# A change to a kernel

A Trainium2 kernel in raw Bass. Each change is traced through the code before it is run; then its result is given, and at the end why.

## The inputs

From the reference program:

~~~python
D_MODEL = 2048
BATCH = 1
SEQ = 128
DEPTH = 2
DEC_BATCH = 1
DEC_SEQ = 512
PAST_LEN = 128
GRID_W = 64
HEAD_DIM = 128
ATT_HEADS = 8
ATT_KV_HEADS = 2
ATT_WIDTH = ATT_HEADS * HEAD_DIM
KV_WIDTH = ATT_KV_HEADS * HEAD_DIM
CONV_WIDTH = D_MODEL // 4
GLA_HEADS = 4
GLA_DK = 64
GLA_DV = 128
GLA_KW = GLA_HEADS * GLA_DK
GLA_VW = GLA_HEADS * GLA_DV
GLA_RANK = 16
GLA_TAU = 16.0
GLA_CHUNK = 64
Q_BLOCK = 128
ROPE_THETA = 10000.0
EPS = 1e-6
MIX_WIDTH = ATT_WIDTH + CONV_WIDTH + GLA_VW
PROJ_SIZES = (ATT_WIDTH, KV_WIDTH, KV_WIDTH, ATT_WIDTH,
              CONV_WIDTH, CONV_WIDTH, CONV_WIDTH, CONV_WIDTH,
              GLA_KW, GLA_KW, GLA_VW, GLA_VW, 2 * GLA_RANK)
SPLIT_POINTS = tuple(int(s) for s in np.cumsum(PROJ_SIZES)[:-1])
IN_WIDTH = sum(PROJ_SIZES)
kernel_name = "hybrid_diffusion_prefix_trunk_step"
_drawn_inputs = setup_inputs
def setup_inputs(seed: int = 0) -> dict:
    key = jax.random.key(seed)
    ks = jax.random.split(key, 20)
    f32 = jnp.float32
    nrm = lambda k, s: jax.random.normal(k, s, f32)
    return {
        "x_prompt": nrm(ks[0], (BATCH, SEQ, D_MODEL)),
        "x_sample": nrm(ks[1], (DEC_BATCH, DEC_SEQ, D_MODEL)),
        "cache_k": nrm(ks[2], (DEC_BATCH, DEPTH, PAST_LEN, ATT_KV_HEADS, HEAD_DIM)),
        "cache_v": nrm(ks[3], (DEC_BATCH, DEPTH, PAST_LEN, ATT_KV_HEADS, HEAD_DIM)),
        "state_gla": 0.5 * nrm(ks[4], (DEC_BATCH, DEPTH, 2, GLA_HEADS, GLA_DK, GLA_DV)),
        "c": nrm(ks[5], (DEC_BATCH, D_MODEL)),
        "c_ctx": nrm(ks[6], (D_MODEL,)),
        "w_mod": 0.5 * nrm(ks[7], (DEPTH, D_MODEL, 3 * D_MODEL)) * D_MODEL ** -0.5,
        "b_mod": 0.01 * nrm(ks[8], (DEPTH, 3 * D_MODEL)),
        "norm_w": 1.0 + 0.02 * nrm(ks[9], (DEPTH, D_MODEL)),
        "w_in": nrm(ks[10], (DEPTH, D_MODEL, IN_WIDTH)) * D_MODEL ** -0.5,
        "q_norm_w": 1.0 + 0.02 * nrm(ks[11], (DEPTH, HEAD_DIM)),
        "k_norm_w": 1.0 + 0.02 * nrm(ks[12], (DEPTH, HEAD_DIM)),
        "conv_w": nrm(ks[13], (DEPTH, 3, CONV_WIDTH)) * 3 ** -0.5,
        "gla_a_up": nrm(ks[14], (DEPTH, 2, GLA_RANK, GLA_KW)) * GLA_RANK ** -0.5,
        "gla_a_bias": 0.1 * nrm(ks[15], (DEPTH, 2, GLA_KW)),
        "gla_norm_w": 1.0 + 0.02 * nrm(ks[16], (DEPTH, GLA_DV)),
        "w_out": nrm(ks[17], (DEPTH, MIX_WIDTH, D_MODEL)) * MIX_WIDTH ** -0.5,
        "final_norm_w": 1.0 + 0.02 * nrm(ks[18], (D_MODEL,)),
    }
def setup_inputs(seed=0):
    import zlib
    import numpy as np
    out = dict(_drawn_inputs(seed))
    spreads = {}
    factors = {'cache_k': 8.0,
     'cache_v': 8.0,
     'state_gla': 8.0,
     'q_norm_w': 8.0,
     'k_norm_w': 8.516,
     'gla_norm_w': 8.0,
     'final_norm_w': 8.019}
    for name, (base, spread) in spreads.items():
        noise = np.random.default_rng([zlib.crc32(name.encode()), seed]).standard_normal(out[name].shape)
        drawn = base * np.exp(spread * noise) if base else spread * noise
        out[name] = __import__('jax').numpy.asarray(drawn.astype(out[name].dtype))
    for name, factor in factors.items():
        out[name] = (out[name] * factor).astype(out[name].dtype)
    return out
~~~

## The kernel

This version passes the check below. Parts that the changes do not touch are left out, as marked.

~~~python
from contextlib import ExitStack
import numpy as np
import concourse.bass as bass
from concourse import mybir
F32 = mybir.dt.float32
F32R = mybir.dt.float32r
ALU = mybir.AluOpType
ACT = mybir.ActivationFunctionType
AX = mybir.AxisListType
P = 128
SEQ, DEC, PAST = 128, 512, 128
TOK = DEC + SEQ
TT = TOK // P
DEPTH = 2
D = 2048
KT = D // P
HD = 128
HEADS, KVH = 8, 2
GROUP = HEADS // KVH
KEYS = DEC + PAST
CH = 64
NCH = TOK // CH
DEC_CH = DEC // CH
GLA_H, DK, DV, RANK = 4, 64, 128, 16
PAIRS = GLA_H // 2
TAU = 16.0
GRID_W = 64
EPS = 1e-6
ATT_W, KV_W, CONV_W, GKW, GVW = HEADS * HD, KVH * HD, D // 4, GLA_H * DK, GLA_H * DV
CONV_T = CONV_W // P
SIZES = [ATT_W, KV_W, KV_W, ATT_W, CONV_W, CONV_W, CONV_W, CONV_W, GKW, GKW, GVW, GVW]
T_AQ, T_AK, T_AV, T_AG, T_CH, T_CB, T_CC, T_CG, T_GQ, T_GK, T_GV, T_GG, T_LR = [
    int(x) // P for x in np.cumsum([0] + SIZES)]
RUNS = [(T_AQ, (T_AG - T_AQ) // 2, False), (T_GQ, (T_GG - T_GQ) // 2, False), (T_AG, (T_CH - T_AG) // 2, True),
        (T_GG, (T_LR - T_GG) // 2, True)]
RUN_PAIRS = sum(n for _, n, _ in RUNS)
IN_PAIRS = RUN_PAIRS + HEADS
FENCES = 4
OUT_PAIRS = KT // 2
HALF_K = KT // 2
assert HEADS == HALF_K
MOD_T = 3 * KT
MOD_N = 512
MOD_CHUNKS = 3 * D // MOD_N
MOD_STEP = MOD_T // RUN_PAIRS
FILL = KT // PAIRS
LR_W = 2 * RANK
R_BMOD, R_NORM, R_Q, R_K = 0, MOD_T, MOD_T + KT, MOD_T + KT + 1
R_CONV = R_K + 1
R_ABIAS = R_CONV + 3 * CONV_T
R_GNORM = R_ABIAS + 2 * PAIRS
ROWS = R_GNORM + 1
HALF = TOK // 2
AT = 512 - HALF
CLAMP = 40.0 * TAU
STATES = DEC_CH + 1 + SEQ // CH + 1
def state_at(z, chunk):
    if chunk < DEC_CH:
        return chunk if z == 0 else DEC_CH - 1 - chunk
    n = chunk - DEC_CH
    return DEC_CH + 1 + (n if z == 0 else SEQ // CH - 1 - n)
STEPS = [(n, DEC_CH - 1 - n) for n in range(DEC_CH - 1)] + [(DEC_CH + n, NCH - 1 - n) for n in range(SEQ // CH)]
NAMES = """gla_lr_in x_part0 x_part1 rows_in x_in consts_in rows_turned vecs_ready head_ready embed_turned x_taken x_squared
# ... lines 64 to 74 left out
SEED = 1
SEEDED = """x_acc x_part0 x_part1 conv_out wmod_used0 wmod_used1 wmod_used2 wmod_used3 split0 split1 mod_half mod_acc
# ... lines 77 to 79 left out
def backbone(nc, io):
    with ExitStack() as ctx:
        def sb(name, shape, dtype=F32, stack=ctx):
            return stack.enter_context(nc.sbuf_tensor(name, shape, dtype))
        s = {name: ctx.enter_context(nc.semaphore(name)) for name in NAMES}
        proj_dram = nc.dram_tensor("proj_scratch", [T_LR + 1, P, TOK], F32)
        x_dram = nc.dram_tensor("x_scratch", [P, KT, TOK], F32)
# ... lines 87 to 90 left out
        vecs = sb("vecs", [P, DEPTH, ROWS])
# ... lines 92 to 94 left out
        mod_raw = sb("mod_raw", [P, DEPTH, MOD_T, 2])
        mod = sb("mod", [P, MOD_T, 2])
# ... lines 97 to 104 left out
        r_a = sb("r_a", [P, TOK])
        r_b = sb("r_b", [P, TOK])
        with ExitStack() as proj_space:
            def ps_(name, shape, dtype=F32, stack=proj_space):
                return sb(name, shape, dtype, stack)
# ... lines 110 to 112 left out
                def mx(name, shape, dtype=F32, stack=mixers):
                    return sb(name, shape, dtype, stack)
# ... lines 115 to 158 left out
        psP = [ctx.enter_context(nc.psum_tensor(f"psP{i}", [P, 1024], F32)) for i in range(2)]
        psT = ctx.enter_context(nc.psum_tensor("psT", [P, 1024], F32))
        psO = ctx.enter_context(nc.psum_tensor("psO", [P, 1024], F32))
        FIRST, SECOND = IN_PAIRS, IN_PAIRS + OUT_PAIRS
        per_layer = IN_PAIRS + 2 * OUT_PAIRS
        block = ctx.enter_context(nc.Block())
        def fence(eng, n):
            eng.drain().then_inc(s["phase_over"], 1)
            eng.wait_ge(s["phase_over"], 4 * n)
        @block.sync
        def _(sp):
# ... lines 170 to 187 left out
            def weight_pair(w, first, i, occ):
                for slot in range(2):
                    sp.wait_ge(s[f"split{slot}"], occ + i + SEED)
                    sp.dma_start(raw[slot][:], w[:, :, bass.ds((i * 2 + slot) * P + first * P, P)])\
                        .then_inc(s[f"raw_in{slot}"], 16)
# ... lines 193 to 197 left out
                    sp.dma_start(wmod[q][:], wm[:, q * KT // 4:(q + 1) * KT // 4, bass.ds(i * MOD_N, MOD_N)])\
                        .then_inc(s[f"wmod_in{q}"], 16)
            def mod_weights(l, u):
                nxt = io["w_mod"][l + 1].rearrange("(k p) n -> p k n", p=P)
                for hf, used in enumerate(("mod_half", "mod_acc")):
                    sp.wait_ge(s[used], u + l * RUN_PAIRS + SEED)
                    sp.dma_start(mraw[hf][:], nxt[:, hf * KT // 2:(hf + 1) * KT // 2, bass.ds(u * MOD_STEP * P, MOD_STEP * P)])\
                        .then_inc(s[f"mraw_in{hf}"], 16)
            for l in range(DEPTH):
                occ = l * per_layer
                w_in = io["w_in"][l].rearrange("(k p) n -> p k n", p=P)
                if l > 0:
                    weight_pair(w_in, 0, 0, occ)
                sp.wait_ge(s["phase_over"], 4 * (FENCES * l + 1))
                sp.dma_start(x_dram[:], xf[:]).then_inc(s["x_saved"], 16)
                if l + 1 < DEPTH:
                    mod_weights(l, 0)
                before = 0
                for run, (first, pairs, _) in enumerate(RUNS):
                    with sp.Fori(int(run == 0), pairs) as i:
                        weight_pair(w_in, first, i, occ + before)
                        if l + 1 < DEPTH:
                            mod_weights(l, i + before)
                    before += pairs
                sp.wait_ge(s["split0"], occ + RUN_PAIRS + SEED)
                sp.dma_start(raw[0][:, :, 0:LR_W], w_in[:, :, T_LR * P:T_LR * P + LR_W]).then_inc(s["lr_in"], 16)
                sp.wait_ge(s["phase_over"], 4 * (FENCES * l + 2))
# ... lines 225 to 248 left out
                def half_weights(half, j, i, base):
                    sp.wait_ge(s[f"split{j % 2}"], occ + base + i + SEED)
                    sp.dma_start(raw[j % 2][:, 0:HALF_K, :], w_out[:, half * HALF_K:(half + 1) * HALF_K,
                                                                   bass.ds(i * (2 * P) + j % 2 * P, P)])\
                        .then_inc(s[f"raw_in{j % 2}"], 16)
                def old_x(j, i):
                    sp.dma_start(old[j % 2][:], x_dram[:, bass.ds(i * 2 + j % 2, 1), :].rearrange("p a t -> p (a t)"))\
                        .then_inc(s[f"old_in{j % 2}"], 16)
                def conv_in(j):
                    sp.wait_ge(s["conv_out"], 2 * (j + l * CONV_T) + SEED)
                    for m, first in enumerate((T_CH, T_CB, T_CC)):
                        sp.dma_start(cin[:, m, :], proj_dram[j + first]).then_inc(s["conv_in"], 16)
                def fill_in(j):
                    if j >= 2:
                        half_weights(0, j, j // 2, FIRST)
                    sp.wait_ge(s[f"x_part{j % 2}"], 16 * (l * OUT_PAIRS + j // 2) + SEED)
                    old_x(j, j // 2)
# ... lines 266 to 320 left out
        def _(pe):
            def spread(out, lhsT, rhs, start=True, stop=True):
                pe.matmul(out[:, 0:512], lhsT, rhs[:, 0:512], start=start, stop=stop)
                return pe.matmul(out[:, 512:TOK], lhsT, rhs[:, 512:TOK], start=start, stop=stop)
# ... lines 325 to 373 left out
            def pair(i, occ, operand=None, done=0):
                for slot in range(2):
                    pe.wait_ge(s[f"split{slot}"], i + occ + 1 + SEED)
                    pe.wait_ge(s[f"taken{slot}"], i + occ + SEED)
                    project(slot, operand if slot == 0 else None, done).then_inc(s[f"tile_done{slot}"], 1)
            def project_quarter(slot, quarter, n):
# ... lines 380 to 389 left out
                if quarter == 3:
                    mm.then_inc(s[f"tile_done{slot}"], 1)
            def half_tile(j, out, n, done, waits=None):
                slot, at = j % 2, j // 2 % 2 * HALF_K
                pe.wait_ge(s[f"split{slot}"], n + 1 + SEED)
                pe.wait_ge(s[done[0]], done[1])
                for k in range(HALF_K):
                    if waits is not None and k % 2 == 0:
                        pe.wait_ge(s["mix_split"], waits + k + 2)
                    for w, x in ((high, operand_high), (high, operand_low), (low, operand_high)):
                        for half in range(2):
                            mm = pe.matmul(out[:, AT + half * HALF:AT + (half + 1) * HALF], w[slot][:, at + k, :],
                                           x[:, k, half * HALF:(half + 1) * HALF],
                                           start=(k == 0 and w is high and x is operand_high),
                                           stop=(k == HALF_K - 1 and w is low))
                mm.then_inc(s[f"tile_done{slot}"], 1)
            def mod_sums(l, u):
                pe.wait_ge(s["mod_acc"], u + l * RUN_PAIRS + 1 + SEED)
                pe.wait_ge(s["mod_taken"], u + l * RUN_PAIRS + MOD_CHUNKS // 2 + SEED)
                for n in range(MOD_STEP):
                    for v in range(2):
                        mm = pe.matmul(psT[:, 2 * n + v:2 * n + v + 1], macc[:, v, n * P:(n + 1) * P],
                                       ones[:, 0:1], start=True, stop=True)
                mm.then_inc(s["mod_summed"], 1)
            for l in range(DEPTH):
                occ = l * per_layer
                fence(pe, FENCES * l + 1)
                spread(psO, ones[:], sq_sum).then_inc(s["stat_summed"], 1)
                pair(0, occ, "x_split", KT * l)
                if l + 1 < DEPTH:
                    mod_sums(l, 0)
                before = 0
                for run, (first, pairs, _) in enumerate(RUNS):
                    with pe.Fori(int(run == 0), pairs) as i:
                        pair(i, occ + before)
                        if l + 1 < DEPTH:
                            mod_sums(l, i + before)
                    before += pairs
                pe.wait_ge(s["lr_split"], 2 * l + 2)
                pe.wait_ge(s["taken0"], occ + RUN_PAIRS + SEED)
                project(0).then_inc(s["lr_done"], 1)
                fence(pe, FENCES * l + 2)
                with pe.Fori(0, KVH) as g:
# ... lines 433 to 435 left out
                    pe.wait_ge(s["gated"], hd0 + SEED)
                    spread(psO, ones[:], ksq).then_inc(s["k_stat"], 1)
                    pe.wait_ge(s["k_normed"], kv + 1 + SEED)
                    pe.matmul(psO[:, 0:DEC], rotate[:], kn[:, 0:DEC], start=True, stop=True).then_inc(s["k_rot"], 1)
                    pe.wait_ge(s["v_in"], kv * 16 + 16)
                    pe.wait_ge(s["ck_in"], kv * 16 + 16)
# ... lines 442 to 450 left out
                        def score(i):
                            pe.wait_ge(s["probs_made"], hd * TT + i + SEED)
                            if i < TT - 1:
                                q = qr[:, i * P:(i + 1) * P]
                                pe.matmul(psP[1][:, 0:512], q, keys[:, 0:512], start=True, stop=True)
                                mm = pe.matmul(psP[1][:, 512:KEYS], q, keys[:, 512:KEYS], start=True, stop=True)
                            else:
                                mm = pe.matmul(psP[1][:, 0:SEQ], qw[:, DEC:TOK], keys[:, KEYS:KEYS + SEQ],
                                               start=True, stop=True)
                            mm.then_inc(s["scored"], 1)
                        def turn(i):
                            pe.wait_ge(s["probs_scaled"], hd * TT + i + 1)
                            pe.wait_ge(s["pt_copied"], hd * TT + i + SEED)
                            for j in range(KEYS // P if i < TT - 1 else 1):
                                mm = pe.transpose(psT[:, j * P:(j + 1) * P], probs[i % 2][:, j * P:(j + 1) * P], ident[:])
                            mm.then_inc(s["prob_turned"], 1)
# ... lines 467 to 495 left out
                with pe.Fori(0, PAIRS) as pr:
                    gp = pr + l * PAIRS
                    def fill(*tiles):
                        for f in tiles:
                            n = pr * (FILL // 2) + (f // 2 + occ + FIRST)
                            half_tile(f, psO, n, (f"taken{1 - f % 2}", n + f % 2 + SEED), l * KT if f == 0 else None)
                    fill(0, 1)
                    pe.wait_ge(s["gla_lr_in"], gp * 16 * 3 + 16 * 3)
                    pe.wait_ge(s["g_out"], gp * 2 + SEED)
                    for z in range(2):
                        spread(psP[z], aup[:, z, :], lr).then_inc(s["g_logit"], 1)
                    pe.wait_ge(s["gla_in"], gp * 16 * 6 + 16 * 6)
                    for hh in range(2):
                        pe.wait_ge(s["g_tok"], gp * 4 + hh + SEED)
                        for i in range(TT):
                            mm = pe.transpose(psT[:, i * P:(i + 1) * P], gv[:, hh, i * P:(i + 1) * P], ident[:])
# ... lines 512 to 524 left out
                                               start=True, stop=True)
                        mm.then_inc(s["g_att"], 1)
                    pe.wait_ge(s["g_hat"], gp * 4 + 4)
                    for z in range(2):
                        pe.wait_ge(s["g_tok"], gp * 4 + 2 + z + SEED)
                        for i in range(TT):
                            mm = pe.transpose(psT[:, i * P:(i + 1) * P], gm[:, z, i * P:(i + 1) * P], ident[:])
                        mm.then_inc(s["g_turned"], 1)
                    pe.wait_ge(s["g_tok"], gp * 4 + 4 + SEED)
                    pe.wait_ge(s["g_masked"], gp * TT + TT)
                    for n, (fwd, bwd) in enumerate(STEPS):
# ... lines 536 to 581 left out
        def _(act):
# ... lines 583 to 595 left out
            with act.Fori(0, MOD_CHUNKS // 2) as i:
# ... lines 597 to 601 left out
                act.activation(mod_raw[:, 0, bass.ds(i * (2 * MOD_N // P), 2 * MOD_N // P), :].rearrange("p a b -> p (a b)"),
                               psO[:, 0:4 * MOD_N // P], ACT.Copy).then_inc(s["mod_taken"], 1)
            def ln_exp(src, tmp, out, ready, n, ln_sem, exp_sem):
                act.wait_ge(s[ready], n + (SEED if ready in SEEDED else 0))
                act.activation(tmp, src, ACT.Ln).then_inc(s[ln_sem], 1)
                act.wait_ge(s[ln_sem], n)
                act.activation(out, tmp, ACT.Exp, scale=-0.5).then_inc(s[exp_sem], 1)
            for l in range(DEPTH):
                occ = l * per_layer
                fence(act, FENCES * l + 1)
                ln_exp(r_a[:], rstd[:], r_b[:], "stat_var", l + 1, "stat_ln", "stat_exp")
                act.wait_ge(s["mod_ready"], l + 1)
                with act.Fori(0, KT // 2) as i:
                    for slot in range(2):
                        act.wait_ge(s[f"scaled{slot}"], i + l * KT // 2 + 1)
# ... lines 617 to 626 left out
                for run, (first, pairs, gate) in enumerate(RUNS):
                    with act.Fori(0, pairs) as i:
                        for slot in range(2):
                            act.wait_ge(s[f"stored{slot}"], i * 16 + (before + l * IN_PAIRS) * 16 + SEED)
                            act.wait_ge(s[f"tile_done{slot}"], i + occ + before + 1 + SEED)
                            act.activation(stage[slot][:], psP[slot][:, AT:AT + TOK], ACT.Silu if gate else ACT.Copy)\
                                .then_inc(s[f"taken{slot}"], 1)
                            act.wait_ge(s[f"taken{slot}"], i + occ + before + 1 + SEED)
                            act.dma_start(proj_dram[bass.ds(i * 2 + (slot + first), 1)].rearrange("a p t -> p (a t)"),
                                          stage[slot][:]).then_inc(s[f"stored{slot}"], 16)
                        if l + 1 < DEPTH:
                            act.wait_ge(s["mod_summed"], i + before + l * RUN_PAIRS + 1 + SEED)
                            act.activation(mod_raw[:, l + 1, bass.ds((i + before) * MOD_STEP, MOD_STEP), :].rearrange("p a b -> p (a b)"),
                                           psT[:, 0:2 * MOD_STEP], ACT.Copy).then_inc(s["mod_taken"], 1)
                    before += pairs
                for slot in range(2):
                    act.wait_ge(s[f"stored{slot}"], 16 * (IN_PAIRS * l + RUN_PAIRS) + SEED)
                act.wait_ge(s["lr_done"], l + 1)
                act.activation(stage[0][0:LR_W, :], psP[0][0:LR_W, AT:AT + TOK], ACT.Copy).then_inc(s["lr_taken"], 1)
                act.wait_ge(s["lr_taken"], l + 1)
                act.dma_start(proj_dram[T_LR, 0:LR_W, :], stage[0][0:LR_W, :]).then_inc(s["lr_stored"], 16)
# ... lines 648 to 676 left out
                        def prob(i):
                            width = KEYS if i < TT - 1 else SEQ
                            act.wait_ge(s["nm_ready"], hd * TT + i + 1)
                            act.wait_ge(s["prob_turned"], hd * TT + max(i - 1, 0) + SEED)
                            act.activation(probs[i % 2][:, 0:width], psP[1][:, 0:width], ACT.Exp,
                                           bias=nm[:, i:i + 1], scale=qs[:, i:i + 1], accum_out=sums[:, i:i + 1])\
                                .then_inc(s["probs_made"], 1)
                        def take(i):
                            act.wait_ge(s["prob_turned"], hd * TT + i + 1 + SEED)
                            if i < TT - 1:
                                act.activation(probs_t[:, :, i * P:(i + 1) * P],
                                               psT[:, 0:KEYS].rearrange("p (a b) -> p a b", b=P), ACT.Copy)\
                                    .then_inc(s["pt_copied"], 1)
                            else:
                                act.activation(probs_p[:], psT[:, 0:P], ACT.Copy).then_inc(s["pt_copied"], 1)
                        def take_tile(slot):
                            n = g * GROUP + h
                            act.wait_ge(s[f"stored{slot}"], n * 16 + (RUN_PAIRS + l * IN_PAIRS) * 16 + SEED)
                            act.wait_ge(s[f"tile_done{slot}"], n + occ + RUN_PAIRS + 1 + SEED)
                            act.activation(stage[slot][:], psP[0][:, AT:AT + TOK], ACT.Copy).then_inc(s[f"taken{slot}"], 1)
                            act.wait_ge(s[f"taken{slot}"], n + occ + RUN_PAIRS + 1 + SEED)
                            act.dma_start(proj_dram[bass.ds(n * 2 + (slot + T_CH), 1)].rearrange("a p t -> p (a t)"),
                                          stage[slot][:]).then_inc(s[f"stored{slot}"], 16)
# ... lines 700 to 718 left out
                    def keep_sum(f):
                        act.wait_ge(s[f"taken{f % 2}"], pr * (FILL // 2) + (f // 2 + occ + FIRST + 1 + SEED))
                        act.dma_start(x_dram[:, bass.ds(pr * FILL + f, 1), :].rearrange("p a t -> p (a t)"), old[f % 2][:])\
                            .then_inc(s[f"x_part{f % 2}"], 16)
# ... lines 723 to 782 left out
        def _(dve):
# ... lines 784 to 793 left out
            def refine(out, v, r0, tmp, exp_sem, n, step_sem, base, scale=None):
                dve.wait_ge(s[exp_sem], n)
                dve.scalar_tensor_tensor(tmp, r0, -0.5, r0, ALU.mult, ALU.mult).then_inc(s[step_sem], 1)
                dve.wait_ge(s[step_sem], base + 1)
                dve.tensor_tensor(tmp, tmp, v, ALU.mult).then_inc(s[step_sem], 1)
                dve.wait_ge(s[step_sem], base + 2)
                return dve.scalar_tensor_tensor(out, tmp, 1.5, r0, ALU.add, ALU.mult)
            def split(slot, i, occ, whole):
                dve.wait_ge(s[f"raw_in{slot}"], (i + occ) * 16 + 16)
                dve.wait_ge(s[f"tile_done{slot}"], i + occ + SEED)
                dve.tensor_copy(high[slot][:], raw[slot][:]).then_inc(s[f"high{slot}"], 1)
                dve.wait_ge(s[f"high{slot}"], i + whole + 1)
                dve.tensor_tensor(low[slot][:], raw[slot][:], high[slot][:].bitcast(F32), ALU.subtract)\
                    .then_inc(s[f"split{slot}"], 1)
            def split_quarter(slot, quarter, n, quarters):
                if quarter == 0:
                    dve.wait_ge(s[f"raw_in{slot}"], n * 16 + 16)
                    dve.wait_ge(s[f"tile_done{slot}"], n + SEED)
                part = slice(quarter * KT // 4, (quarter + 1) * KT // 4)
                dve.tensor_copy(high[slot][:, part], raw[slot][:, part]).then_inc(s[f"high_quarter{slot}"], 1)
                dve.wait_ge(s[f"high_quarter{slot}"], quarters * 4 + quarter + 1)
                m = dve.tensor_tensor(low[slot][:, part], raw[slot][:, part], high[slot][:, part].bitcast(F32), ALU.subtract)
                if quarter == 3:
                    m.then_inc(s[f"split{slot}"], 1)
            def split_half(j, n, whole):
                slot, part = j % 2, slice(j // 2 % 2 * HALF_K, (j // 2 % 2 + 1) * HALF_K)
                dve.wait_ge(s[f"raw_in{slot}"], n * 16 + 16)
                dve.wait_ge(s[f"tile_done{slot}"], n - 1 + SEED)
                dve.tensor_copy(high[slot][:, part], raw[slot][:, 0:HALF_K]).then_inc(s[f"high{slot}"], 1)
                dve.wait_ge(s[f"high{slot}"], whole + 1)
                dve.tensor_tensor(low[slot][:, part], raw[slot][:, 0:HALF_K], high[slot][:, part].bitcast(F32),
                                  ALU.subtract).then_inc(s[f"split{slot}"], 1)
            def mix_low(at):
                with dve.Fori(0, HALF_K) as k:
                    dve.wait_ge(s["mix_high"], k + (at + 1))
                    dve.tensor_tensor(operand_low[:, bass.ds(k, 1), :], xf[:, bass.ds(k + at % KT, 1), :],
                                      operand_high[:, bass.ds(k, 1), :].bitcast(F32), ALU.subtract)\
                        .then_inc(s["mix_split"], 1)
            def add_product(dst, product, j, tile, n, loaded):
                slot = j % 2
                dve.wait_ge(s[f"tile_done{slot}"], n + 1 + SEED)
                dve.wait_ge(s[f"old_in{slot}"], loaded * 16 + 16)
                for v, part in ((0, slice(0, DEC)), (1, slice(DEC, TOK))):
                    m = dve.scalar_tensor_tensor(dst(part), product[:, AT:AT + TOK][:, part],
                                                 mod[:, bass.ds(tile + 2 * KT, 1), v:v + 1].rearrange("p a b -> p (a b)"),
                                                 old[slot][:, part], ALU.mult, ALU.add)
                m.then_inc(s[f"taken{slot}"], 1)
            def mod_tiles(u):
                dve.wait_ge(s["mod_summed"], u + SEED)
                for n in range(KT):
                    hf, k = n // (KT // 2), n % (KT // 2)
                    if k == 0:
                        dve.wait_ge(s[f"mraw_in{hf}"], u * 16 + 16)
                    for v in range(2):
                        c = cond[:, n, v:v + 1]
                        if n == 0:
                            m = dve.tensor_scalar(macc[:, v, :], mraw[hf][:, k, :], c, None, ALU.mult)
                        else:
                            if v == 0:
                                dve.wait_ge(s["mod_step0"], u * (KT - 1) + n + SEED)
                            elif n == KT // 2:
                                dve.wait_ge(s["mod_half"], u + 1 + SEED)
                            else:
                                dve.wait_ge(s["mod_step1"], u * (KT - 2) + (n if n < KT // 2 else n - 1) + SEED)
                            m = dve.scalar_tensor_tensor(macc[:, v, :], mraw[hf][:, k, :], c,
                                                         macc[:, v, :], ALU.mult, ALU.add)
                        if v == 0 and n < KT - 1:
                            m.then_inc(s["mod_step0"], 1)
                        elif v == 1 and n == KT // 2 - 1:
                            m.then_inc(s["mod_half"], 1)
                        elif v == 1 and n == KT - 1:
                            m.then_inc(s["mod_acc"], 1)
                        elif v == 1:
                            m.then_inc(s["mod_step1"], 1)
            for l in range(DEPTH):
# ... lines 869 to 871 left out
                fence(dve, FENCES * l + 1)
                dve.wait_ge(s["mod_taken"], MOD_CHUNKS // 2 + l * RUN_PAIRS + SEED)
                dve.wait_ge(s["vecs_ready"], DEPTH)
                dve.tensor_tensor(mod[:], mod_raw[:, l], vecs[:, l, R_BMOD:R_BMOD + MOD_T].unsqueeze(2)
                                  .to_broadcast([P, MOD_T, 2]), ALU.add).then_inc(s["mod_added"], 1)
                dve.wait_ge(s["mod_added"], l + 1)
                dve.scalar_tensor_tensor(mod_a[:], mod[:, KT:2 * KT, :], 1.0, vecs[:, l, R_NORM:R_NORM + KT].unsqueeze(2)
                                         .to_broadcast([P, KT, 2]), ALU.add, ALU.mult).then_inc(s["mod_ready"], 1)
                dve.wait_ge(s["stat_summed"], l + 1)
                dve.tensor_scalar(r_a[:], psO[:, 0:TOK], 1.0 / D, EPS, ALU.mult, ALU.add).then_inc(s["stat_var"], 1)
                refine(rstd[:], r_a[:], r_b[:], sq_sum[:], "stat_exp", l + 1, "stat_rs", 3 * l)\
                    .then_inc(s["stat_rs"], 1)
# ... lines 884 to 893 left out
                                          x_high[:, bass.ds(i * 2 + slot, 1), :].rearrange("p a b -> p (a b)").bitcast(F32),
                                          ALU.subtract).then_inc(s["x_split"], 1)
                split(1, 0, occ, whole)
                if l + 1 < DEPTH:
                    mod_tiles(l * RUN_PAIRS)
                before = 0
                for run, (first, pairs, _) in enumerate(RUNS):
                    with dve.Fori(int(run == 0), pairs) as i:
                        for slot in range(2):
                            split(slot, i, occ + before, whole + before)
                        if l + 1 < DEPTH:
                            mod_tiles(i + (before + l * RUN_PAIRS))
                    before += pairs
                dve.wait_ge(s["lr_in"], 16 * (l + 1))
                dve.wait_ge(s["tile_done0"], occ + RUN_PAIRS + SEED)
                dve.tensor_copy(high[0][:, :, 0:LR_W], raw[0][:, :, 0:LR_W]).then_inc(s["lr_split"], 1)
                dve.wait_ge(s["lr_split"], 2 * l + 1)
# ... lines 911 to 917 left out
                with dve.Fori(0, KVH) as g:
                    kv = g + l * KVH
                    hd0 = g * GROUP + l * HEADS
                    dve.wait_ge(s["k_stat"], kv + 1 + SEED)
                    dve.tensor_scalar(r_a[:], psO[:, 0:TOK], 1.0 / HD, EPS, ALU.mult, ALU.add).then_inc(s["k_var"], 1)
                    refine(rstd[:], r_a[:], r_b[:], ksq[:], "k_exp", kv + 1, "k_n", kv * 3).then_inc(s["k_n"], 1)
                    dve.wait_ge(s["k_n"], kv * 3 + 3)
# ... lines 925 to 934 left out
                    with dve.Fori(0, GROUP) as h:
# ... lines 936 to 953 left out
                        def row_max(i):
                            width = KEYS if i < TT - 1 else SEQ
                            dve.wait_ge(s["scored"], hd * TT + i + 1)
                            dve.tensor_reduce(mx_[:, i:i + 1], psP[1][:, 0:width], AX.X, ALU.max)\
                                .then_inc(s["max_step"], 1)
                            dve.wait_ge(s["max_step"], hd * TT + i + 1)
                            dve.tensor_scalar(nm[:, i:i + 1], mx_[:, i:i + 1], qs[:, i:i + 1], -1.0, ALU.mult, ALU.mult)\
                                .then_inc(s["nm_ready"], 1)
                        def scale_probs(i):
                            width = KEYS if i < TT - 1 else SEQ
                            dve.wait_ge(s["probs_made"], hd * TT + i + 1 + SEED)
                            dve.reciprocal(inv[:, i:i + 1], sums[:, i:i + 1]).then_inc(s["inv_ready"], 1)
                            dve.wait_ge(s["inv_ready"], hd * TT + i + 1)
                            dve.tensor_scalar(probs[i % 2][:, 0:width], probs[i % 2][:, 0:width], inv[:, i:i + 1], None,
                                              ALU.mult).then_inc(s["probs_scaled"], 1)
# ... lines 969 to 978 left out
                        dve.tensor_tensor(xf[:, bass.ds(g * GROUP + h, 1), :].rearrange("p a b -> p (a b)"),
                                          psO[:, 0:TOK], ag[:], ALU.mult).then_inc(s["gated"], 1)
                fence(dve, FENCES * l + 3)
                dve.memset(aup[:], 0.0).then_inc(s["aup_clear"], 1)
                mix_low(l * KT)
                with dve.Fori(0, PAIRS) as pr:
                    gp = pr + l * PAIRS
                    def split_fill(*tiles):
                        for f in tiles:
                            i = pr * (FILL // 2) + f // 2
                            split_half(f, i + (occ + FIRST), i + (whole + RUN_PAIRS))
                    def add_fill(f):
                        i = pr * (FILL // 2) + f // 2
                        add_product(lambda part: old[f % 2][:, part], psO, f, pr * FILL + f, i + (occ + FIRST),
                                    i + l * KT)
                    split_fill(1)
                    add_fill(0)
                    split_fill(2)
                    add_fill(1)
                    dve.wait_ge(s["g_z"], gp * 2 + 2)
                    dve.tensor_scalar(gm[:], gz[:], 0.0, None, ALU.min).then_inc(s["g_min"], 1)
                    dve.wait_ge(s["g_min"], gp + 1)
                    dve.scalar_tensor_tensor(gz[:].rearrange("p a b -> p (a b)"), gm[:].rearrange("p a b -> p (a b)"), 2.0,
# ... lines 1002 to 1070 left out
                                m.then_inc(s["g_state"], 1)
                    split_fill(7)
                    add_fill(5)
                    for hh in range(2):
                        n = gp * 2 + hh
                        dve.wait_ge(s["g_ostat"], n + 1)
                        dve.tensor_scalar(r_a[:], psT[:, 0:TOK], 1.0 / DV, EPS, ALU.mult, ALU.add).then_inc(s["g_ovar"], 1)
                        refine(rstd[:], r_a[:], r_b[:], sq_sum[:], "g_oexp", n + 1, "g_on", n * 3).then_inc(s["g_on"], 1)
                        dve.wait_ge(s["g_on"], n * 3 + 3)
                        dve.scalar_tensor_tensor(stage[hh][:], psP[hh][:, 0:TOK], vecs[:, l, R_GNORM:R_GNORM + 1], rstd[:],
                                                 ALU.mult, ALU.mult).then_inc(s["g_normed"], 1)
                        dve.wait_ge(s["g_normed"], n + 1)
                        dve.tensor_tensor(xf[:, bass.ds(pr * 2 + (KT - GLA_H + hh), 1), :].rearrange("p a b -> p (a b)"),
                                          stage[hh][:], gg[:, hh, :], ALU.mult).then_inc(s["g_out"], 1)
                        add_fill(6 + hh)
                    split_fill(8)
                fence(dve, FENCES * l + 4)
                mix_low(l * KT + HALF_K)
                def finish(i, last=False):
                    for f in range(4):
                        if not (last and f == 3):
                            after = i * 2 + (f + 1) // 2
                            split_half(f + 1, after + (occ + SECOND), after + (whole + RUN_PAIRS + OUT_PAIRS))
                        add_product(lambda part: xf[:, bass.ds(i * 4 + f, 1), part].rearrange("p a b -> p (a b)"),
                                    psP[f % 2], f, i * 4 + f, i * 2 + (f // 2 + occ + SECOND),
                                    i * 2 + (f // 2 + l * KT + OUT_PAIRS))
# ... lines 1097 to 1128 left out
                    def tap(t, dst):
                        return pool.tensor_tensor(dst, cu[:, t:t + TOK + 1],
                                                  vecs[:, l, bass.ds(j + (R_CONV + t * CONV_T), 1)]
                                                  .to_broadcast([P, TOK + 1]), ALU.mult)
# ... lines 1133 to 1155 left out
_INS = ["x_prompt", "x_sample", "cache_k", "cache_v", "state_gla", "c", "c_ctx", "w_mod", "b_mod", "norm_w", "w_in",
        "q_norm_w", "k_norm_w", "conv_w", "gla_a_up", "gla_a_bias", "gla_norm_w", "w_out", "final_norm_w"]
_OUTS = {"y_prompt": (1, SEQ, D), "y_sample": (1, DEC, D), "new_k": (1, DEPTH, SEQ, KVH, HD),
# ... lines 1159 to 1182 left out
def kernel(**inputs):
# ... lines 1184 to 1186 left out
    arrays, io = {}, {}
    given = {name: np.ascontiguousarray(inputs[name]) for name in _INS}
    given.update(tables())
    for name, a in given.items():
        arrays[f"in_{name}_dram"] = a
        io[name] = nc.dram_tensor(f"in_{name}_dram", a.shape, mybir.dt.from_np(a.dtype), kind="ExternalInput").ap()
    for name, shape in _OUTS.items():
        io[name] = nc.dram_tensor(f"out_{name}_dram", shape, F32, kind="ExternalOutput").ap()
# ... lines 1195 to 1198 left out
~~~

## The check

Each version is built for the chip and then run in the instruction-level simulator with its race detector on. The run must end, and the outputs must be finite and agree with the reference within bounds. A version can fail by a data race, a semaphore race, a deadlock, NaN or inf, wrong values, a read of memory that it has not written, or a refusal by the build. The simulator fills memory that was never written with NaN and refuses most reads of bytes that still belong to an earlier tile. The race detector takes semaphore waits and drains, with what follows from them, as order. Queue order serves between TensorE's matmuls and transposes, except in the row-tile case below; on another engine it does not order a compute instruction's write after an earlier compute instruction's read, whatever the distance. It also counts as data races, when nothing orders them, two engines on one PSUM bank and 32-partition quadrant, reads included; two matmuls from different row tiles of one tiling mode into one bank and quadrant; and two Pool instructions in which different Q7 cores both read or both write the same 16 partitions, the cores being counted from each operand's start partition. A wait on an engine's compute instruction covers its earlier compute instructions. Most reads of SBUF or PSUM bytes last written under another tensor's name are refused, padding included.

## Change 1, to the kernel above

~~~diff
--- before.py
+++ after.py
@@ -41,8 +41,11 @@
 assert HEADS == HALF_K
 MOD_T = 3 * KT
 MOD_N = 512
-MOD_CHUNKS = 3 * D // MOD_N
-MOD_STEP = MOD_T // RUN_PAIRS
+MOD_CHUNKS = 2 * D // MOD_N
+GATE_STEP, NEXT_STEP = KT // RUN_PAIRS, 2 * KT // RUN_PAIRS
+MOD_STEP = GATE_STEP + NEXT_STEP
+def mod_step(l):
+    return MOD_STEP if l + 1 < DEPTH else GATE_STEP
 FILL = KT // PAIRS
 LR_W = 2 * RANK
 R_BMOD, R_NORM, R_Q, R_K = 0, MOD_T, MOD_T + KT, MOD_T + KT + 1
@@ -162,6 +165,8 @@
         FIRST, SECOND = IN_PAIRS, IN_PAIRS + OUT_PAIRS
         per_layer = IN_PAIRS + 2 * OUT_PAIRS
         block = ctx.enter_context(nc.Block())
+        def fill_place(f):
+            return psT if f in (1, 3, 7) else psO
         def fence(eng, n):
             eng.drain().then_inc(s["phase_over"], 1)
             eng.wait_ge(s["phase_over"], 4 * n)
@@ -198,11 +203,16 @@
                     sp.dma_start(wmod[q][:], wm[:, q * KT // 4:(q + 1) * KT // 4, bass.ds(i * MOD_N, MOD_N)])\
                         .then_inc(s[f"wmod_in{q}"], 16)
             def mod_weights(l, u):
-                nxt = io["w_mod"][l + 1].rearrange("(k p) n -> p k n", p=P)
+                own = io["w_mod"][l].rearrange("(k p) n -> p k n", p=P)
                 for hf, used in enumerate(("mod_half", "mod_acc")):
+                    part = slice(hf * KT // 2, (hf + 1) * KT // 2)
                     sp.wait_ge(s[used], u + l * RUN_PAIRS + SEED)
-                    sp.dma_start(mraw[hf][:], nxt[:, hf * KT // 2:(hf + 1) * KT // 2, bass.ds(u * MOD_STEP * P, MOD_STEP * P)])\
+                    sp.dma_start(mraw[hf][:, :, 0:GATE_STEP * P], own[:, part, bass.ds(u * (GATE_STEP * P) + 2 * D, GATE_STEP * P)])\
                         .then_inc(s[f"mraw_in{hf}"], 16)
+                    if l + 1 < DEPTH:
+                        nxt = io["w_mod"][l + 1].rearrange("(k p) n -> p k n", p=P)
+                        sp.dma_start(mraw[hf][:, :, GATE_STEP * P:], nxt[:, part, bass.ds(u * (NEXT_STEP * P), NEXT_STEP * P)])\
+                            .then_inc(s[f"mraw_in{hf}"], 16)
             for l in range(DEPTH):
                 occ = l * per_layer
                 w_in = io["w_in"][l].rearrange("(k p) n -> p k n", p=P)
@@ -210,14 +220,12 @@
                     weight_pair(w_in, 0, 0, occ)
                 sp.wait_ge(s["phase_over"], 4 * (FENCES * l + 1))
                 sp.dma_start(x_dram[:], xf[:]).then_inc(s["x_saved"], 16)
-                if l + 1 < DEPTH:
-                    mod_weights(l, 0)
+                mod_weights(l, 0)
                 before = 0
                 for run, (first, pairs, _) in enumerate(RUNS):
                     with sp.Fori(int(run == 0), pairs) as i:
                         weight_pair(w_in, first, i, occ + before)
-                        if l + 1 < DEPTH:
-                            mod_weights(l, i + before)
+                        mod_weights(l, i + before)
                     before += pairs
                 sp.wait_ge(s["split0"], occ + RUN_PAIRS + SEED)
                 sp.dma_start(raw[0][:, :, 0:LR_W], w_in[:, :, T_LR * P:T_LR * P + LR_W]).then_inc(s["lr_in"], 16)
@@ -406,7 +414,7 @@
             def mod_sums(l, u):
                 pe.wait_ge(s["mod_acc"], u + l * RUN_PAIRS + 1 + SEED)
                 pe.wait_ge(s["mod_taken"], u + l * RUN_PAIRS + MOD_CHUNKS // 2 + SEED)
-                for n in range(MOD_STEP):
+                for n in range(mod_step(l)):
                     for v in range(2):
                         mm = pe.matmul(psT[:, 2 * n + v:2 * n + v + 1], macc[:, v, n * P:(n + 1) * P],
                                        ones[:, 0:1], start=True, stop=True)
@@ -416,14 +424,12 @@
                 fence(pe, FENCES * l + 1)
                 spread(psO, ones[:], sq_sum).then_inc(s["stat_summed"], 1)
                 pair(0, occ, "x_split", KT * l)
-                if l + 1 < DEPTH:
-                    mod_sums(l, 0)
+                mod_sums(l, 0)
                 before = 0
                 for run, (first, pairs, _) in enumerate(RUNS):
                     with pe.Fori(int(run == 0), pairs) as i:
                         pair(i, occ + before)
-                        if l + 1 < DEPTH:
-                            mod_sums(l, i + before)
+                        mod_sums(l, i + before)
                     before += pairs
                 pe.wait_ge(s["lr_split"], 2 * l + 2)
                 pe.wait_ge(s["taken0"], occ + RUN_PAIRS + SEED)
@@ -498,12 +504,17 @@
                     def fill(*tiles):
                         for f in tiles:
                             n = pr * (FILL // 2) + (f // 2 + occ + FIRST)
-                            half_tile(f, psO, n, (f"taken{1 - f % 2}", n + f % 2 + SEED), l * KT if f == 0 else None)
+                            if f == 7:
+                                pe.wait_ge(s["g_ovar"], gp * 2 + 2 + SEED)
+                            done = {5: ("taken0", n + 1 + SEED), 6: ("taken1", n + SEED)}
+                            half_tile(f, fill_place(f), n, done.get(f, (f"taken{f % 2}", n + SEED)),
+                                      l * KT if f == 0 else None)
                     fill(0, 1)
                     pe.wait_ge(s["gla_lr_in"], gp * 16 * 3 + 16 * 3)
                     pe.wait_ge(s["g_out"], gp * 2 + SEED)
                     for z in range(2):
                         spread(psP[z], aup[:, z, :], lr).then_inc(s["g_logit"], 1)
+                    pe.wait_ge(s["taken1"], pr * (FILL // 2) + (occ + FIRST + 1 + SEED))
                     pe.wait_ge(s["gla_in"], gp * 16 * 6 + 16 * 6)
                     for hh in range(2):
                         pe.wait_ge(s["g_tok"], gp * 4 + hh + SEED)
@@ -525,6 +536,7 @@
                                                start=True, stop=True)
                         mm.then_inc(s["g_att"], 1)
                     pe.wait_ge(s["g_hat"], gp * 4 + 4)
+                    pe.wait_ge(s["taken1"], pr * (FILL // 2) + (occ + FIRST + 2 + SEED))
                     for z in range(2):
                         pe.wait_ge(s["g_tok"], gp * 4 + 2 + z + SEED)
                         for i in range(TT):
@@ -610,7 +622,7 @@
                 occ = l * per_layer
                 fence(act, FENCES * l + 1)
                 ln_exp(r_a[:], rstd[:], r_b[:], "stat_var", l + 1, "stat_ln", "stat_exp")
-                act.wait_ge(s["mod_ready"], l + 1)
+                act.wait_ge(s["mod_ready"], 2 * l + 1)
                 with act.Fori(0, KT // 2) as i:
                     for slot in range(2):
                         act.wait_ge(s[f"scaled{slot}"], i + l * KT // 2 + 1)
@@ -634,10 +646,13 @@
                             act.wait_ge(s[f"taken{slot}"], i + occ + before + 1 + SEED)
                             act.dma_start(proj_dram[bass.ds(i * 2 + (slot + first), 1)].rearrange("a p t -> p (a t)"),
                                           stage[slot][:]).then_inc(s[f"stored{slot}"], 16)
+                        act.wait_ge(s["mod_summed"], i + before + l * RUN_PAIRS + 1 + SEED)
+                        m = act.activation(mod_raw[:, l, bass.ds((i + before) * GATE_STEP + 2 * KT, GATE_STEP), :]
+                                           .rearrange("p a b -> p (a b)"), psT[:, 0:2 * GATE_STEP], ACT.Copy)
                         if l + 1 < DEPTH:
-                            act.wait_ge(s["mod_summed"], i + before + l * RUN_PAIRS + 1 + SEED)
-                            act.activation(mod_raw[:, l + 1, bass.ds((i + before) * MOD_STEP, MOD_STEP), :].rearrange("p a b -> p (a b)"),
-                                           psT[:, 0:2 * MOD_STEP], ACT.Copy).then_inc(s["mod_taken"], 1)
+                            m = act.activation(mod_raw[:, l + 1, bass.ds((i + before) * NEXT_STEP, NEXT_STEP), :]
+                                               .rearrange("p a b -> p (a b)"), psT[:, 2 * GATE_STEP:2 * MOD_STEP], ACT.Copy)
+                        m.then_inc(s["mod_taken"], 1)
                     before += pairs
                 for slot in range(2):
                     act.wait_ge(s[f"stored{slot}"], 16 * (IN_PAIRS * l + RUN_PAIRS) + SEED)
@@ -838,16 +853,18 @@
                                                  mod[:, bass.ds(tile + 2 * KT, 1), v:v + 1].rearrange("p a b -> p (a b)"),
                                                  old[slot][:, part], ALU.mult, ALU.add)
                 m.then_inc(s[f"taken{slot}"], 1)
-            def mod_tiles(u):
+            def mod_tiles(l, i):
+                u, width = i + l * RUN_PAIRS, mod_step(l) * P
                 dve.wait_ge(s["mod_summed"], u + SEED)
                 for n in range(KT):
                     hf, k = n // (KT // 2), n % (KT // 2)
                     if k == 0:
-                        dve.wait_ge(s[f"mraw_in{hf}"], u * 16 + 16)
+                        loads = 2 if l + 1 < DEPTH else 1
+                        dve.wait_ge(s[f"mraw_in{hf}"], i * (16 * loads) + (l * RUN_PAIRS * 32 + 16 * loads))
                     for v in range(2):
                         c = cond[:, n, v:v + 1]
                         if n == 0:
-                            m = dve.tensor_scalar(macc[:, v, :], mraw[hf][:, k, :], c, None, ALU.mult)
+                            m = dve.tensor_scalar(macc[:, v, 0:width], mraw[hf][:, k, 0:width], c, None, ALU.mult)
                         else:
                             if v == 0:
                                 dve.wait_ge(s["mod_step0"], u * (KT - 1) + n + SEED)
@@ -855,8 +872,8 @@
                                 dve.wait_ge(s["mod_half"], u + 1 + SEED)
                             else:
                                 dve.wait_ge(s["mod_step1"], u * (KT - 2) + (n if n < KT // 2 else n - 1) + SEED)
-                            m = dve.scalar_tensor_tensor(macc[:, v, :], mraw[hf][:, k, :], c,
-                                                         macc[:, v, :], ALU.mult, ALU.add)
+                            m = dve.scalar_tensor_tensor(macc[:, v, 0:width], mraw[hf][:, k, 0:width], c,
+                                                         macc[:, v, 0:width], ALU.mult, ALU.add)
                         if v == 0 and n < KT - 1:
                             m.then_inc(s["mod_step0"], 1)
                         elif v == 1 and n == KT // 2 - 1:
@@ -872,8 +889,8 @@
                 fence(dve, FENCES * l + 1)
                 dve.wait_ge(s["mod_taken"], MOD_CHUNKS // 2 + l * RUN_PAIRS + SEED)
                 dve.wait_ge(s["vecs_ready"], DEPTH)
-                dve.tensor_tensor(mod[:], mod_raw[:, l], vecs[:, l, R_BMOD:R_BMOD + MOD_T].unsqueeze(2)
-                                  .to_broadcast([P, MOD_T, 2]), ALU.add).then_inc(s["mod_added"], 1)
+                dve.tensor_tensor(mod[:, 0:2 * KT], mod_raw[:, l, 0:2 * KT], vecs[:, l, R_BMOD:R_BMOD + 2 * KT].unsqueeze(2)
+                                  .to_broadcast([P, 2 * KT, 2]), ALU.add).then_inc(s["mod_added"], 1)
                 dve.wait_ge(s["mod_added"], l + 1)
                 dve.scalar_tensor_tensor(mod_a[:], mod[:, KT:2 * KT, :], 1.0, vecs[:, l, R_NORM:R_NORM + KT].unsqueeze(2)
                                          .to_broadcast([P, KT, 2]), ALU.add, ALU.mult).then_inc(s["mod_ready"], 1)
@@ -894,15 +911,13 @@
                                           x_high[:, bass.ds(i * 2 + slot, 1), :].rearrange("p a b -> p (a b)").bitcast(F32),
                                           ALU.subtract).then_inc(s["x_split"], 1)
                 split(1, 0, occ, whole)
-                if l + 1 < DEPTH:
-                    mod_tiles(l * RUN_PAIRS)
+                mod_tiles(l, 0)
                 before = 0
                 for run, (first, pairs, _) in enumerate(RUNS):
                     with dve.Fori(int(run == 0), pairs) as i:
                         for slot in range(2):
                             split(slot, i, occ + before, whole + before)
-                        if l + 1 < DEPTH:
-                            mod_tiles(i + (before + l * RUN_PAIRS))
+                        mod_tiles(l, i + before)
                     before += pairs
                 dve.wait_ge(s["lr_in"], 16 * (l + 1))
                 dve.wait_ge(s["tile_done0"], occ + RUN_PAIRS + SEED)
@@ -980,7 +995,11 @@
                                           psO[:, 0:TOK], ag[:], ALU.mult).then_inc(s["gated"], 1)
                 fence(dve, FENCES * l + 3)
                 dve.memset(aup[:], 0.0).then_inc(s["aup_clear"], 1)
+                dve.wait_ge(s["mod_taken"], MOD_CHUNKS // 2 + (l + 1) * RUN_PAIRS + SEED)
+                dve.tensor_tensor(mod[:, 2 * KT:], mod_raw[:, l, 2 * KT:], vecs[:, l, R_BMOD + 2 * KT:R_BMOD + MOD_T]
+                                  .unsqueeze(2).to_broadcast([P, KT, 2]), ALU.add).then_inc(s["mod_ready"], 1)
                 mix_low(l * KT)
+                dve.wait_ge(s["mod_ready"], 2 * l + 2)
                 with dve.Fori(0, PAIRS) as pr:
                     gp = pr + l * PAIRS
                     def split_fill(*tiles):
@@ -989,7 +1008,7 @@
                             split_half(f, i + (occ + FIRST), i + (whole + RUN_PAIRS))
                     def add_fill(f):
                         i = pr * (FILL // 2) + f // 2
-                        add_product(lambda part: old[f % 2][:, part], psO, f, pr * FILL + f, i + (occ + FIRST),
+                        add_product(lambda part: old[f % 2][:, part], fill_place(f), f, pr * FILL + f, i + (occ + FIRST),
                                     i + l * KT)
                     split_fill(1)
                     add_fill(0)
@@ -1071,12 +1090,16 @@
                                 m.then_inc(s["g_state"], 1)
                     split_fill(7)
                     add_fill(5)
+                    def spread_taken(hh):
+                        dve.wait_ge(s["g_ostat"], gp * 2 + hh + 1)
+                        dve.tensor_scalar(r_a[:], psT[:, 0:TOK], 1.0 / DV, EPS, ALU.mult, ALU.add).then_inc(s["g_ovar"], 1)
+                    spread_taken(0)
                     for hh in range(2):
                         n = gp * 2 + hh
-                        dve.wait_ge(s["g_ostat"], n + 1)
-                        dve.tensor_scalar(r_a[:], psT[:, 0:TOK], 1.0 / DV, EPS, ALU.mult, ALU.add).then_inc(s["g_ovar"], 1)
                         refine(rstd[:], r_a[:], r_b[:], sq_sum[:], "g_oexp", n + 1, "g_on", n * 3).then_inc(s["g_on"], 1)
                         dve.wait_ge(s["g_on"], n * 3 + 3)
+                        if hh == 0:
+                            spread_taken(1)
                         dve.scalar_tensor_tensor(stage[hh][:], psP[hh][:, 0:TOK], vecs[:, l, R_GNORM:R_GNORM + 1], rstd[:],
                                                  ALU.mult, ALU.mult).then_inc(s["g_normed"], 1)
                         dve.wait_ge(s["g_normed"], n + 1)
~~~

### Trace

1. The hunks, in order.
 - Constants: MOD_CHUNKS becomes 8. GATE_STEP, NEXT_STEP and `mod_step(l)` are new, and MOD_STEP is redefined.
 - `fill_place`: tiles 1, 3 and 7 go to psT, the others to psO.
 - SP: `mod_weights` runs in both layers, with one or two DMAs per mraw half on mraw_in.
 - PE: `mod_sums` runs in both layers. `fill` gets new waits, and two taken1 waits are added.
 - ACT: the mod_ready count becomes 2l+1. Gate columns are copied in every layer and next-layer columns only in layer 0.
 - DVE: `mod_tiles(l, i)`, narrower mod adds, a later gate add, and the `add_fill` product place.
 - DVE: `spread_taken` moves the second r_a write ahead of the first normalisation.

2. Sizes. T values are 0, 8, 10, 12, 20, 24, 28, 32, 36, 38, 40, 44, 48. RUNS hold 6, 4, 4 and 2 pairs, so RUN_PAIRS=16 and IN_PAIRS=24. KT=16 gives GATE_STEP=1, NEXT_STEP=2, MOD_STEP=3. The old MOD_STEP was 48//16=3, so mraw and macc need no growth.

3. Coverage of mod_raw. The ACT prologue makes 4 trips of 8 tiles: 0..31 of layer 0. Gate unit u writes tile 32+u, for u=0..15: 32..47. Next-layer unit u writes tiles 2u and 2u+1 of layer 1: 0..31. Layer 1 fills its own 32..47. Source columns are 2D+u·128 for the gate and u·256 for the next layer, and they match. Every tile is written before its add.

4. Layout inside one unit. mraw columns 0:128 are gate and 128:384 are next. macc keeps that order. PE writes psT column 2n+v, so gate is 0:2 and next is 2:6. ACT reads `psT[:, 0:2 * GATE_STEP]` and `psT[:, 2 * GATE_STEP:2 * MOD_STEP]`, which agree. In layer 1 the width is 128 and only psT 0:2 is written and read.

5. Can mraw_in be met early by two DMAs? In layer 0, i=0 waits 32, i=7 waits 256 and i=15 waits 512. Layer 1 waits 512+16i+16: 528 first and 768 last. SP loads unit u only after mod_half or mod_acc reaches u+16l+1, which means DVE has consumed the previous unit after its own full wait. No other load is in flight on that semaphore.

6. Unit chain counts. In layer 1 unit 0, DVE waits mod_summed 17: seed plus 16, met. mod_step0 waits 16·15+n+1, which matches 15 increments per unit. mod_half waits 18 after its 17th increment on top of the seed. PE waits mod_acc 18, then mod_taken 16+4+1=21: seed, 4 prologue and 16 units. ACT waits mod_summed 18 for that unit. The unit order on SP, PE, DVE and ACT is the one layer 0 had, so no cycle appears.

7. `m.then_inc(s["mod_taken"], 1)` sits on the later ACT copy. A wait on it covers the earlier copy, so PE may overwrite psT. ACT and PE cannot meet in psT's bank.

8. mod and mod_ready. DVE raises mod_ready to 1 at `mod_a`, 2 at the gate add, 3 and 4 in layer 1. ACT waits 1 and then 3, so layer 1 cannot pass on the gate add of layer 0. DVE waits 2 and 4 before the pair loop. The gate add waits mod_taken 21 and 37, both complete. Its tiles 32..47 do not overlap the shift tiles, and the previous layer's readers are behind a fence. `cond` is now read in layer 1; its allocation is not printed.

9. psO across fills. Tile 0 waits taken0 for the previous tile 6, and 2 waits for 0. Tile 4 waits for 2. Tile 5 waits `("taken0", n + 1 + SEED)`, which is tile 4. Tile 6 waits `("taken1", n + SEED)`, where n has index 3, so tiles 1, 3 and 5 are taken. Each psO writer follows the previous reader.

10. psT across fills. Tile 1 waits for the previous tile 7. The gv transposes wait taken1 at index 1, so tile 1 has been read. The gm transposes wait index 2, so tile 3 has been read. Is the last gv transpose copied out before tile 3 overwrites psT? That depends on where fill 3 stands among lines left out; the printed lines do not decide it.

11. Tile 7 waits g_ovar gp·2+3, which is both spread reads plus a seed. At gp=0 this needs 3: seed plus two increments. Whether g_ovar is seeded is in the unprinted part of SEEDED. `SEED if ready in SEEDED` in `ln_exp` shows that some variance semaphore is seeded. DVE issues both g_ovar increments before `add_fill(6)`, so tile 7 does not wait on its own consumer, provided both spreads precede it on PE.

12. `spread_taken(1)` writes r_a before normalisation 0. The ACT Ln of hh=0 read r_a before its Exp, and DVE waited on g_oexp. The DVE multiply that reads r_a is covered by g_on n·3+3, waited just before. r_a is closed.

13. Does the earlier g_ovar let ACT's next Ln touch something that normalisation 0 still reads? Normalisation 0 reads rstd. The printed layer-start call is `ln_exp(r_a[:], rstd[:], r_b[:], ...)`, with rstd as scratch. If the GLA call does the same with no other wait, Ln for hh=1 could write rstd under that read. The GLA call is not printed. r_b is safe, because the last refine step has completed.

14. Does waiting for g_ostat 2 before g_normed 1 form a cycle? It would if the second square waited on g_normed. sq_sum as refine scratch is free at g_on, which is already waited. No printed line shows the cycle.

15. Weighing. The modulation split balances in layout, counts and order, and fill ownership is complete in the printed lines. The riskiest new access is fill 1 or 3 in psT beside the transposes, closed by the two taken1 waits. A data race on rstd or on psT at fill 3 is the likeliest failure, but neither follows from a printed line. The forecast is a pass with clear doubt.

Verdict before the run: it passes the check (chance of passing: 60 in 100).

### Result

The version failed with a data race.

~~~text
PsumBankConflict: PSUM bank conflict (core 0): PE WRITE(psT) and the earlier Activation READ(psT) both use PSUM bank 4, partitions 0-31, and nothing orders them: the earlier instruction is Activation instruction #347 and engine PE is only synchronized with Activation instructions through #346.
Prior Instruction I-7130 : ACT Activation wait:S[g_turned]>=R[Activation_tmp_7127] out=[dt.float32@v_tok_set+128:[[1280, 128], [256, 5], [1, 128]]] in=[dt.float32@psT_set:[[1024, 128], [1, 640]], 0, 1, 0] func=ActivationFunctionType.Copy  update:S[g_tok]++1
Current Instruction I-2951 :  PE Matmult wait:S[taken1]>=R[PE_tmp_2751] out=[dt.float32@psT_set+192:[[1024, 128], [1, 320]]] in=[dt.float32r@x_high_set:[[10240, 128], [1, 320]], dt.float32r@high1_set+1024:[[2048, 128], [1, 128]]] start_tensor_calc=True stop_tensor_calc=False tile_size=(128, 128) tile_position=(0, 0) 
~~~

## Trying a fix

Step 10 found it. The write at `psT` 192 with `high1_set+1024` is fill 3; its `taken1` wait covers ACT only through #346. #347 is the second gv copy, which raises `g_tok` to gp*4+2 plus seed, so fill 3 must wait for that count.

~~~diff
--- before.py
+++ after.py
@@ -505,4 +505,6 @@
                         for f in tiles:
                             n = pr * (FILL // 2) + (f // 2 + occ + FIRST)
+                            if f == 3:
+                                pe.wait_ge(s["g_tok"], gp * 4 + 2 + SEED)
                             if f == 7:
                                 pe.wait_ge(s["g_ovar"], gp * 2 + 2 + SEED)
~~~

The wait orders both gv copies before the first matmul of fill 3. The copy was already the earlier instruction in the failing run, so fill 3 stands after its transposes and no cycle is likely. Tiles 1 and 7 have their own waits. The remaining doubt is step 13: a second Ln that likely writes `rstd` under normalisation 0, in lines left out, which this first fault may have hidden. Chance of passing: 62 in 100.

The patched version failed with a data race.

~~~text
RaceCondition: Single-core race (core 0)
WRITE(rstd) without proper synchronization with prior op READ(rstd) which is DVE instruction #1144, but this WRITE is only synchronized with DVE instructions through #1143.
Prior Instruction I-9559 : DVE TensorScalarPtr out=[dt.float32@stage0_set:[[640, 128], [1, 640]]] in=[dt.float32@psP0_set:[[1024, 128], [1, 640]], dt.float32@vecs_set+82:[[166, 128], [1, 1]], dt.float32@rstd_set:[[640, 128], [1, 640]]] op0=AluOpType.mult reverse0=False op1=AluOpType.mult reverse1=False apply_transpose=False is_tensor_scalar_addr=False is_scalar_tensor_tensor=True is_tensor_tensor_scan=False negate_second_output=False  update:S[g_normed]++1
[cut]
~~~

### A second try, on top of the first

The first try held: the `psT` message is gone, and a second fault, which step 13 of the trace suspected, now shows. DVE #1144 is normalisation 0: it reads `psP0`, the R_GNORM column of `vecs` and `rstd`, and writes `stage0`. The other write of `rstd` is known only through #1143. The rest is cut; it is likely the ACT Ln of hh=1, started by the `g_ovar` count from `spread_taken(1)`. Change 1 put that call before normalisation 0, so the count no longer covers the read. Before the change the second increment followed it in the DVE queue. The repair issues `spread_taken(1)` directly after normalisation 0, so one wait on `g_ovar` covers both. It still precedes `add_fill(6)` and so `add_fill(7)`, the latter being what tile 7 in `psT` needs. A new wait in ACT would rest on lines left out.

~~~diff
--- before.py
+++ after.py
@@ -1101,8 +1101,8 @@
                         refine(rstd[:], r_a[:], r_b[:], sq_sum[:], "g_oexp", n + 1, "g_on", n * 3).then_inc(s["g_on"], 1)
                         dve.wait_ge(s["g_on"], n * 3 + 3)
+                        dve.scalar_tensor_tensor(stage[hh][:], psP[hh][:, 0:TOK], vecs[:, l, R_GNORM:R_GNORM + 1], rstd[:],
+                                                 ALU.mult, ALU.mult).then_inc(s["g_normed"], 1)
                         if hh == 0:
                             spread_taken(1)
-                        dve.scalar_tensor_tensor(stage[hh][:], psP[hh][:, 0:TOK], vecs[:, l, R_GNORM:R_GNORM + 1], rstd[:],
-                                                 ALU.mult, ALU.mult).then_inc(s["g_normed"], 1)
                         dve.wait_ge(s["g_normed"], n + 1)
                         dve.tensor_tensor(xf[:, bass.ds(pr * 2 + (KT - GLA_H + hh), 1), :].rearrange("p a b -> p (a b)"),
~~~

The second `g_ovar` increment now follows the `rstd` read of normalisation 0, so a wait on it covers that read, as before the change. No count changes. `g_ostat` 2 is awaited after `g_normed` 1 is issued, which was the old order, and `spread_taken(1)` stays ahead of `add_fill(6)`, so no cycle is added. The doubt left is a further race around tile 7 or in the second layer that these two hid. Chance of passing: 82 in 100.

The patched version passed the check.

The runs confirm both missing orders, and the patch cures both faults; it was not run on a chip. The `psT` message ties #346 to the engine PE, not to the "`taken1` wait", which counts DVE reads. That the ACT Ln writes `rstd` after waiting on `g_ovar` was a guess at left-out lines; the pass fits it. Given up is the issue of the second spread read ahead of normalisation 0; both are DVE instructions, and tile 7 is still released before `add_fill(6)`.

## Why change 1 failed

The check counts two engines on one PSUM bank and quadrant as a race, and the Trainium skill's PSUM page agrees: TensorE and ScalarE there at once raise `PSUM_COLLISION`. A chip is harmed too, since transposed values can be overwritten uncopied. Before the change tile 3 wrote psO.

For `rstd`, a wait on a DVE count covers only the instructions up to the one that raises it. The old order put the reader first.

The trace in hindsight. Step 10 asked the right question, then dropped it: "the printed lines do not decide it". They confine tile 3. The new `taken1` wait at index 2, before the `gm` transposes, needs tile 3 already issued. It directly follows the `g_hat` wait, and no `fill` is printed between `fill(0, 1)` and the `gv` transposes. So tile 3 lies between the start of the `gv` transposes and the `g_hat` wait, ahead of the first printed wait that covers both copies.

Step 15 then called fill ownership "complete in the printed lines" and closed tile 3 with the `taken1` waits. Those count DVE's product reads, and neither orders tile 3 after ACT's copies.

Step 13 named the second fault, and the second run showed a race on `rstd` at normalisation 0. Step 15 named it as well, but set it aside because it did not follow "from a printed line". The printed lines did show that the change moved the second `g_ovar` increment ahead of that read.

To carry over. When a matmul output moves to a PSUM tensor that transposes already use, check at the new writer that PE is ordered, by its own wait or through another engine, after the last engine copy out of that tensor, not only after the reads of the moved product. A completion wait that stands after the inserted writer protects nothing before it. When an increment moves earlier in its queue, list the reads that it used to follow: a wait on it no longer covers them, so each needs its order from elsewhere.
